# A change to a kernel

A Trainium2 kernel in Tile for eight cores. Each change is traced through the code before it is run; then its result is given, and at the end why.

## The inputs

From the reference program:

~~~python
D_MODEL = 1024
BATCH = 1
SEQ = 1024
DEPTH = 2
N_MIXERS = 2
PLE_DIM = 256
FFN_HIDDEN = ((8 * D_MODEL // 3 + 255) // 256) * 256
DA_HEADS = 8
DA_HEAD_DIM = D_MODEL // (2 * DA_HEADS)
Q_BLOCK = 128
NA_HEADS = 16
NA_HEAD_DIM = D_MODEL // NA_HEADS
GRID_W = 64
NA_KR = 8
NA_KC = 16
NORM_EPS = 1e-6
SUBLN_EPS = 1e-5
kernel_name = "hybrid_diffattn_natten_encoder"
_drawn_inputs = setup_float32
def setup_float32(seed: int = 0) -> dict:
    key = jax.random.key(0)
    ks = jax.random.split(key, 24)
    n_a = (DEPTH + 1) // 2
    n_b = DEPTH // 2
    D, F = D_MODEL, FFN_HIDDEN
    f32 = jnp.float32
    def nrm(k, shape, scale):
        return jax.random.normal(k, shape, f32) * scale
    return {
        "x": nrm(ks[0], (BATCH, SEQ, D), 1.0),
        "p": nrm(ks[1], (DEPTH, BATCH, SEQ, PLE_DIM), 1.0),
        "norm_mix": 1.0 + nrm(ks[2], (DEPTH, D), 0.05),
        "norm_ffn": 1.0 + nrm(ks[3], (DEPTH, D), 0.05),
        "norm_ple": 1.0 + nrm(ks[4], (DEPTH, D), 0.05),
        "norm_final": 1.0 + nrm(ks[5], (D,), 0.05),
        "da_w_qkv": nrm(ks[6], (n_a, D, 3 * D), D ** -0.5),
        "da_w_o": nrm(ks[7], (n_a, D, D), D ** -0.5),
        "da_lambda_q1": nrm(ks[8], (n_a, DA_HEAD_DIM), 0.1),
        "da_lambda_k1": nrm(ks[9], (n_a, DA_HEAD_DIM), 0.1),
        "da_lambda_q2": nrm(ks[10], (n_a, DA_HEAD_DIM), 0.1),
        "da_lambda_k2": nrm(ks[11], (n_a, DA_HEAD_DIM), 0.1),
        "da_subln": 1.0 + nrm(ks[12], (n_a, 2 * DA_HEAD_DIM), 0.05),
        "na_w_qkv": nrm(ks[13], (n_b, D, 3 * D), D ** -0.5),
        "na_b_qkv": nrm(ks[14], (n_b, 3 * D), 0.02),
        "na_rpb": nrm(ks[15], (n_b, NA_HEADS, 2 * NA_KR - 1, 2 * NA_KC - 1), 0.5),
        "na_w_o": nrm(ks[16], (n_b, D, D), D ** -0.5),
        "ffn_w_gate": nrm(ks[17], (DEPTH, D, F), D ** -0.5),
        "ffn_w_up": nrm(ks[18], (DEPTH, D, F), D ** -0.5),
        "ffn_w_down": nrm(ks[19], (DEPTH, F, D), F ** -0.5),
        "ple_w_proj": nrm(ks[20], (DEPTH, PLE_DIM, D), PLE_DIM ** -0.5),
        "ple_w_gate": nrm(ks[21], (DEPTH, D, D), D ** -0.5),
    }
def setup_float32(seed=0):
    import zlib
    import numpy as np
    out = dict(_drawn_inputs(seed))
    spreads = {}
    factors = {'norm_ple': 6.074, 'da_lambda_k1': 8.0, 'da_lambda_q2': 8.0, 'na_b_qkv': 4.336}
    for name, (base, spread) in spreads.items():
        noise = np.random.default_rng([zlib.crc32(name.encode()), seed]).standard_normal(out[name].shape)
        drawn = base * np.exp(spread * noise) if base else spread * noise
        out[name] = __import__('jax').numpy.asarray(drawn.astype(out[name].dtype))
    for name, factor in factors.items():
        out[name] = (out[name] * factor).astype(out[name].dtype)
    return out
def setup_inputs():
    return {k: jnp.asarray(v).astype(jnp.bfloat16) for k, v in setup_float32(0).items()}
~~~

## The kernel

This version passes the check below.

~~~python
import math
from contextlib import ExitStack
import numpy as np
import ml_dtypes
import concourse.bass as bass
from concourse import mybir
BF = mybir.dt.bfloat16
F32 = mybir.dt.float32
AF = mybir.ActivationFunctionType
ALU = mybir.AluOpType
AX = mybir.AxisListType
ALL8 = ("core_a", "core_b", "hbm")
GROUPS = [list(range(8))]
D = 1024
FF = 2816
def input_shard_spec():
    return {
        "x": (None, ALL8, None),
        "p": (None, None, ALL8, None),
        "na_rpb": (None, ALL8, None, None),
    }
def _consts():
    bf = ml_dtypes.bfloat16
    ident = np.eye(128, dtype=np.float32).astype(bf)
    pos = np.arange(1024)
    hi = (pos // 128 * 128).astype(np.float32)
    lo = (pos % 128).astype(np.float32)
    one = np.ones(1024, np.float32)
    qpos = np.stack([0 * one, hi, lo, one, one])
    qpos = np.stack([qpos, qpos], 1).astype(bf)
    kpos = np.zeros((8, 5, 2, 2, 1024), np.float32)
    corr = np.zeros((8, 128, 128), np.float32)
    d = np.arange(128)
    for c in range(8):
        s8 = 8.0 * 2.0 ** (-(c + 1))
        left = np.stack([-s8 * one, -s8 * one, s8 * hi, s8 * lo])
        kpos[c, 0] = 1.0
        kpos[c, 1:, 0] = left[:, None, :]
        kpos[c, 1:, 1] = -left[:, None, :]
        corr[c] = -2.0 * s8 * np.maximum(d[None, :] - d[:, None], 0)
    cols = np.arange(64)
    cs = np.clip(cols - 8, 0, 48)
    ok = (cols[None, :] >= cs[:, None]) & (cols[None, :] < cs[:, None] + 16)
    mask = np.where(ok, 0.0, -1e30).astype(np.float32)
    mask = np.concatenate([mask[::-1], mask[::-1]], 0)
    flip = np.zeros((128, 128), np.float32)
    for hh in range(2):
        for i in range(64):
            flip[hh * 64 + i, hh * 64 + 63 - i] = 1.0
    ident = np.stack([ident, flip.astype(bf)])
    return ident, qpos, kpos.astype(bf), corr.astype(bf), mask.astype(bf)
def kernel(tc, ins, outs):
    nc = tc.nc
    out = outs[0]
    ident_np, qpos_np, kpos_np, corr_np, mask_np = _consts()
    ident_d = nc.inline_tensor(ident_np, name="c_ident")
    qpos_d = nc.inline_tensor(qpos_np, name="c_qpos")
    kpos_d = nc.inline_tensor(kpos_np, name="c_kpos")
    corr_d = nc.inline_tensor(corr_np, name="c_corr")
    mask_d = nc.inline_tensor(mask_np, name="c_mask")
    rpb_pad = nc.dram_tensor("rpb_pad", [30, 128], BF)
    lam_init = 0.8 - 0.6 * math.exp(0.0)
    V, S, G, T, Y = nc.vector, nc.scalar, nc.gpsimd, nc.tensor, nc.sync
    x = ins["x"]
    PSUM = bass.MemoryType.PSUM
    es = ExitStack()
    ET = mybir.EngineType
    ORD = {ET.PE, ET.Activation, ET.DVE, ET.Pool, ET.SP}
    const = es.enter_context(tc.tile_pool(name="const", bufs=1))
    wpool = es.enter_context(tc.tile_pool(name="w", bufs=13))
    acts = es.enter_context(tc.tile_pool(name="acts", bufs=1))
    idf = const.tile([128, 2, 128], BF, name="idf")
    ident, flip = idf[:, 0, :], idf[:, 1, :]
    gnat = [const.tile([n, 128], BF, name=f"gnat{n}") for n in (16, 32)]
    gT = const.tile([128, 3, 2, 8], F32, name="gT")
    neghalf = const.tile([128, 2], F32, name="neghalf")
    G.memset(neghalf[:], -0.5)
    neglam = const.tile([128, 1], F32, name="neglam")
    subl = const.tile([128, 1], F32, name="subl")
    h = acts.tile([128, D], F32, name="h")
    hb = acts.tile([128, D], BF, name="hb")
    hT = acts.tile([128, 8, 128], BF, name="hT")
    xown = acts.tile([128, D], BF, name="xown")
    pps = acts.tile([128, 2, 256], BF, name="pps")
    pT = acts.tile([128, 2, 2, 128], BF, name="pT")
    pp = acts.tile([128, 2, D], BF, name="pp")
    recv = acts.tile([128, 8, 128], BF, name="recv")
    send = acts.tile([128, 8, 128], BF, name="send")
    recv2 = acts.tile([128, 8, 128], BF, name="recv2")
    send2 = acts.tile([128, 8, 128], BF, name="send2")
    aT = acts.tile([128, 22, 128], BF, name="aT")
    gfin = acts.tile([128, D], BF, name="gfin")
    wq1 = acts.tile([128, 8, 3, 128], BF, name="wq1")
    bias = acts.tile([128, 15, 64], BF, name="bias")
    bq = acts.tile([128, 3], F32, name="bq")
    def std(src2d):
        nk = src2d.shape[0] // 128
        def load(gate):
            t = wpool.tile([128, nk, 1024], BF, name="wt", tag="w")
            if gate is not None:
                G.tensor_copy(t[0:1, 0, 0:1], gate)
            Y.dma_start(out=t[:], in_=src2d.rearrange("(k p) c -> p k c", p=128))
            return t
        return load
    def gu_load(layer, c):
        gsrc = ins["ffn_w_gate"][layer].rearrange("(k p) f -> p k f", p=128)
        usrc = ins["ffn_w_up"][layer].rearrange("(k p) f -> p k f", p=128)
        def load(gate):
            t = wpool.tile([128, 8, 512], BF, name="gu", tag="w")
            if gate is not None:
                G.tensor_copy(t[0:1, 0, 0:1], gate)
                G.tensor_copy(t[0:1, 0, 256:257], gate)
            Y.dma_start(out=t[:, :, 0:256], in_=gsrc[:, :, c * 256:(c + 1) * 256])
            Y.dma_start(out=t[:, :, 256:512], in_=usrc[:, :, c * 256:(c + 1) * 256])
            return t
        return load
    def wp_load(gate):
        t = wpool.tile([128, 2, 2, 1024], BF, name="wpt", tag="w")
        Y.dma_start(out=t[:], in_=ins["ple_w_proj"].rearrange("l (k p) c -> p l k c", p=128))
        return t
    plan = [wp_load]
    for layer in range(2):
        w_o = ins["da_w_o"][0] if layer == 0 else ins["na_w_o"][0]
        plan += [std(w_o[i * 512:(i + 1) * 512, :]) for i in range(2)]
        plan += [gu_load(layer, c) for c in range(11)]
        plan += [std(ins["ffn_w_down"][layer, i * 512:min(i * 512 + 512, FF), :]) for i in range(6)]
        plan += [std(ins["ple_w_gate"][layer, i * 512:(i + 1) * 512, :]) for i in range(2)]
    issued = []
    def issue_to(n, gate=None):
        while len(issued) < n:
            issued.append(plan[len(issued)](gate))
            gate = None
    def weight(i):
        issue_to(i + 1)
        return issued[i]
    def rstd(pool, ss, n, eps, tag):
        r = pool.tile([128, n], F32, name=f"rs_{tag}")
        ms = pool.tile([128, n], F32, name=f"ms_{tag}")
        G.tensor_scalar(ms[:], ss, eps, None, ALU.add)
        G.tensor_tensor(r[:], ms[:], neghalf[:, 0:n], ALU.pow)
        return r
    PIECES = [(0, 1), (1, 3), (3, 5), (5, 8)]
    A2A = "R P S F -> S P R F"
    def opened(dsts, n):
        stack = ExitStack()
        cc = stack.enter_context(tc.collective(replica_groups=GROUPS, shared_outs=[d[:] for d in dsts], sems=n))
        return cc, stack
    def alltoall(cc, stack, dst, src):
        cc.remote_dma_broadcast_einops(dst[:], src[:], remote_sem=cc.sems[0], rearrange=A2A)
        cc.wait_inc(cc.sems[0], 16, acquire=[dst[:]])
        stack.close()
    def at(tiles, k, pieces=None):
        for (a, b), t in zip(pieces or PIECES, tiles):
            if k < b:
                return t[:, :, k - a, :]
    def fold(w, a0, a1, layer, eng=None):
        for k in range(8):
            w2 = w[:, k, a0:a1, :].rearrange("p a c -> p (a c)")
            (eng or V).tensor_scalar(w2, w2, gT[:, 0, layer, k:k + 1], None, ALU.mult)
    with tc.tile_pool(name="l0", bufs=1) as l0, \
         tc.tile_pool(name="ps0", bufs=2, space=PSUM) as ps0:
        Q = l0.tile([128, 2, 1024], BF, name="Q")
        K = l0.tile([128, 2, 2, 1024], BF, name="K")
        Vt = l0.tile([128, 8, 132], BF, name="Vt")
        corr = l0.tile([128, 128], BF, name="corr")
        negm = l0.tile([128, 8, 2], BF, name="negm")
        mx = l0.tile([128, 8, 2, 2], F32, name="mx")
        def unit_a(j, i):
            qt, m, hf = 2 * j + (i // 2) % 2, i % 2, i // 4
            e = (qt + 1) * 128
            lo, hi = hf * 512, (hf + 1) * 512
            if j == 0 and i % 3 == 2:
                sa = ps0.tile([128, 512], F32, name="sa", tag="tp", bufs=1)
            else:
                sa = ps0.tile([128, 512], F32, name="sa", tag="sa")
            lhs = Q[0:69, m, qt * 128:e]
            if e < hi:
                b = max(e, lo)
                T.matmul(sa[:, b - lo:512], lhs, K[0:69, 1, m, b:hi], start=True, stop=True)
            if e > lo:
                b = min(e, hi)
                diag = lo < e <= hi
                T.matmul(sa[:, 0:b - lo], lhs, K[0:69, 0, m, lo:b], start=True, stop=not diag)
                if diag:
                    T.matmul(sa[:, b - lo - 128:b - lo], ident, corr[:], start=False, stop=True)
            V.tensor_reduce(mx[:, qt, m, hf:hf + 1], sa[:], AX.X, ALU.max)
        def finish_a(j, red=True):
            if red:
                V.tensor_reduce(negm[:, 2 * j:2 * j + 2, :], mx[:, 2 * j:2 * j + 2], AX.X, ALU.max, negate=True)
            pm = ps0.tile([128, 2, 2, 128], F32, name="pm", tag="tp", bufs=1)
            for m in range(2):
                for q2 in range(2):
                    T.matmul(pm[64:65, m, q2, :], negm[:, 2 * j + q2, m:m + 1], ident, start=True, stop=True)
            S.copy(Q[64:65, :, j * 256:(j + 1) * 256], pm[64:65].rearrange("p m a b -> p m (a b)"))
        with tc.tile_pool(name="l0a", bufs=1) as l0a:
            wq = l0a.tile([128, 8, 3, 128], BF, name="wq")
            xA = [l0a.tile([128, 8, b - a, 128], BF, name=f"xA{a}") for a, b in PIECES]
            xn = l0a.tile([128, D], BF, name="xn")
            ss = l0a.tile([128, 2], F32, name="ss")
            sub_row = l0a.tile([1, 128], BF, name="sub_row")
            lam4 = l0a.tile([128, 4, 64], BF, name="lam4")
            brow = l0a.tile([3, 128], BF, name="brow")
            msk = l0.tile([128, 64], BF, name="msk")
            rp = l0.tile([30, 128], BF, name="rp")
            tab = l0.tile([128, 15, 64], BF, name="tab")
            wsrc = ins["da_w_qkv"][0].rearrange("(k p) c -> p k c", p=128)
            def ld_wq(j):
                q, me = (S, pid_s) if j < 2 else (Y, pid)
                q.dma_start(out=wq[:, :, j, :], in_=wsrc[:, :, bass.ds(me * 128 + j * 1024, 128)])
            with tc.manual_schedule(engines=ORD):
                cc, stack = opened(xA, 4)
                V.memset(ss[:], 0.0)
                S.activation(ss[:], ss[:], AF.Square)
                Y.dma_start(out=xown[:], in_=x[0, :, :])
                Y.dma_start(out=ident, in_=ident_d[0])
                Y.dma_start(out=gnat[0][:], in_=ins["norm_mix"][:, :].rearrange("l (k p) -> (l k) p", p=128))
                pid_s = nc.scalar.partition_id()
                ld_wq(0)
                ld_wq(1)
                pid = nc.sync.partition_id()
                S.activation(xn[:, 0:512], xown[:, 0:512], AF.Square, scale=1.0 / 32, accum_out=ss[:, 0:1])
                V.scalar_tensor_tensor(xn[:, 512:1024], xown[:, 512:1024], 1.0 / 1024, xown[:, 512:1024], ALU.mult, ALU.mult,
                                       accum_out=ss[:, 1:2])
                ms = l0a.tile([128, 1], F32, name="msx")
                V.tensor_scalar(ms[:], ss[:, 1:2], ss[:, 0:1], 1e-6, ALU.add, ALU.add)
                rsx = l0a.tile([128, 1], F32, name="rsx")
                G.tensor_tensor(rsx[:], ms[:], neghalf[:, 0:1], ALU.pow)
                tpg = ps0.tile([128, 16], BF, name="tpg", tag="tp", bufs=1)
                T.transpose(tpg[:], gnat[0][:], ident[0:16, 0:16])
                S.copy(gT[:, 0].rearrange("p l k -> p (l k)"), tpg[:])
                wm = ps0.tile([128, 512], F32, name="wm", tag="tp", bufs=1)
                def warm_x(n):
                    for i in range(n):
                        T.matmul(wm[:, 0:256], ident, xown[:, 0:256], start=True, stop=True)
                warm_x(4)
                for i, (a, b) in enumerate(PIECES):
                    cs = slice(a * 128, b * 128)
                    V.tensor_scalar(xn[:, cs], xown[:, cs], rsx[:], None, ALU.mult)
                    tpx = ps0.tile([128, b - a, 128], BF, name=f"tpx{i}", tag=("po", "po", "sa", "sa")[i])
                    for k in range(a, b):
                        T.transpose(tpx[:, k - a, :], xn[:, k * 128:(k + 1) * 128], ident)
                    if i == 1:
                        S.copy(hT[:, a:b, :], tpx[:])
                    else:
                        V.tensor_copy(hT[:, a:b, :], tpx[:])
                    cc.remote_dma_broadcast_einops(xA[i][:], hT[:, a:b, :], remote_sem=cc.sems[i],
                                                   repeat="R p k t -> S p R k t")
                for i in range(4):
                    cc.wait_inc(cc.sems[i], 16, acquire=[xA[i][:]])
                stack.close()
                V.memset(wq[0:1, 0, 2, 0:1], 0.0)
                ld_wq(2)
                Y.dma_start(out=Q[64:69, :, :], in_=qpos_d[:, :, :])
                Y.dma_start(out=K[64:69, :, :, :], in_=kpos_d[bass.ds(pid, 1)].squeeze(0))
                Y.dma_start(out=corr[:], in_=corr_d[bass.ds(pid, 1)].squeeze(0))
                Y.dma_start(out=sub_row[:], in_=ins["da_subln"][:, :])
                for i, nm in enumerate(("da_lambda_q1", "da_lambda_k1", "da_lambda_q2", "da_lambda_k2")):
                    Y.dma_start(out=lam4[:, i, :], in_=ins[nm][0].partition_broadcast(128))
                Y.dma_start(out=pps[:], in_=ins["p"][:, 0, :, :].rearrange("l t c -> t l c"))
                Y.dma_start(out=msk[:], in_=mask_d[:, :])
                for j in range(3):
                    Y.dma_start(out=brow[j:j + 1, :], in_=ins["na_b_qkv"][:, bass.ds(pid * 128 + j * 1024, 128)])
                for i, nm in enumerate(("norm_ffn", "norm_ple")):
                    Y.dma_start(out=gnat[1][i * 16:(i + 1) * 16, :],
                                in_=ins[nm][:, :].rearrange("l (k p) -> (l k) p", p=128))
                Y.dma_start(out=flip, in_=ident_d[1])
                issue_to(3)
                w1src = ins["na_w_qkv"][0].rearrange("(k p) c -> p k c", p=128)
                for j in range(3):
                    Y.dma_start(out=wq1[:, :, j, :], in_=w1src[:, :, bass.ds(pid * 128 + j * 1024, 128)])
                Y.dma_start(out=gfin[:], in_=ins["norm_final"][:].partition_broadcast(128))
                issue_to(11)
                warm_x(6)
                pqs = {}
                for n in range(2):
                    pqs[0, n] = ps0.tile([128, 512], F32, name="pq", tag="sb", bufs=3)
                for n in range(2):
                    pqs[1, n] = ps0.tile([128, 512], F32, name="pk", tag="po")
                def mm_qk(j, n, i):
                    for k in range(*PIECES[i]):
                        T.matmul(pqs[j, n][:], wq[:, k, j, :], at(xA, k)[:, n * 4:(n + 1) * 4, :],
                                 start=(k == 0), stop=(k == 7))
                def ev_q(n):
                    cs = slice(n * 512, (n + 1) * 512)
                    for m in range(2):
                        S.copy(Q[0:64, m, cs], pqs[0, n][m * 64:(m + 1) * 64, :])
                def ev_k(n):
                    cs = slice(n * 512, (n + 1) * 512)
                    V.tensor_copy(K[0:64, 0, 0, cs], pqs[1, n][0:64, :])
                    S.copy(K[0:64, 0, 1, cs], pqs[1, n][64:128, :])
                def dup_k(n):
                    cs = slice(n * 512, (n + 1) * 512)
                    for m in range(2):
                        V.tensor_copy(K[0:64, 1, m, cs], K[0:64, 0, m, cs])
                pvs = {}
                def mm_v(tt):
                    n = tt // 4
                    if tt % 4 == 0:
                        pvs[n] = ps0.tile([128, 4, 128], F32, name="pv", tag="sb", bufs=3)
                    for k in range(8):
                        T.matmul(pvs[n][:, tt % 4, :], at(xA, k)[:, tt, :], wq[:, k, 2, :],
                                 start=(k == 0), stop=(k == 7))
                    if tt % 4 == 3:
                        S.copy(Vt[:, n * 4:(n + 1) * 4, 0:128], pvs[n][:])
                V.memset(Vt[:, :, 128:129], 1.0)
                fold(wq, 0, 2, 0)
                for i in range(3):
                    for j, n in ((0, 0), (1, 0), (1, 1), (0, 1)):
                        mm_qk(j, n, i)
                fold(wq, 2, 3, 0)
                mm_qk(0, 0, 3)
                ev_q(0)
                mm_qk(1, 0, 3)
                ev_k(0)
                dup_k(0)
                mm_qk(1, 1, 3)
                ev_k(1)
                mm_qk(0, 1, 3)
                unit_a(0, 0)
                unit_a(0, 1)
                dup_k(1)
                ev_q(1)
                unit_a(0, 2)
                for i in range(5):
                    mm_v(i)
                    unit_a(0, 3 + i)
                V.tensor_reduce(negm[:, 0:2, :], mx[:, 0:2], AX.X, ALU.max, negate=True)
                mm_v(5)
                mm_v(6)
                finish_a(0, False)
                unit_a(1, 0)
                mm_v(7)
                unit_a(1, 1)
                ldot = l0a.tile([128, 2, 64], F32, name="ldot")
                lsum = l0a.tile([128, 2], F32, name="lsum")
                l4 = lam4[:].rearrange("p (a b) d -> p a b d", b=2)
                V.tensor_tensor(ldot[:], l4[:, :, 0, :], l4[:, :, 1, :], ALU.mult)
                V.tensor_reduce(lsum[:], ldot[:], AX.X, ALU.add)
                lexp = l0a.tile([128, 2], F32, name="lexp")
                S.activation(lexp[:], lsum[:], AF.Exp)
                V.tensor_tensor(neglam[:], lexp[:, 1:2], lexp[:, 0:1], ALU.subtract)
                V.tensor_scalar(neglam[:], neglam[:], -lam_init, None, ALU.add)
                tpg2 = ps0.tile([128, 32], BF, name="tpg2", tag="tp", bufs=1)
                T.transpose(tpg2[:], gnat[1][:], ident[0:32, 0:32])
                S.copy(gT[:, 1:3].rearrange("p a l k -> p (a l k)"), tpg2[:])
                tpsb = ps0.tile([128, 8], BF, name="tpsb", tag="tp", bufs=1)
                T.transpose(tpsb[:, 0:1], sub_row[:], ident[0:1, 0:1])
                T.transpose(tpsb[:, 4:7], brow[:], ident[0:3, 0:3])
                S.activation(subl[:], tpsb[:, 0:1], AF.Copy, scale=1.0 - lam_init)
                V.tensor_copy(bq[:], tpsb[:, 4:7])
                V.tensor_scalar(bq[:, 0:1], bq[:, 0:1], 0.125, None, ALU.mult)
                G.memset(rp[:], 0.0)
                G.dma_start(out=rp[:, 48:79], in_=ins["na_rpb"][0].rearrange("h a b -> (h a) b"))
                G.dma_start(out=rpb_pad[:, :], in_=rp[:])
                for hh in range(2):
                    G.dma_start(out=tab[hh * 64:(hh + 1) * 64],
                                in_=bass.AP(rpb_pad, hh * 15 * 128, [[1, 64], [128, 15], [1, 64]]))
        with tc.tile_pool(name="l0p", bufs=1) as l0p, tc.tile_pool(name="l0s", bufs=3) as l0s:
            PT = [l0p.tile([128, 8, 2, 256], BF, name=f"PT{i}") for i in range(2)]
            def unit_b(j, kt):
                sb = ps0.tile([128, 2, 256], F32, name="sb", tag="sb", bufs=3)
                qa, qb = 2 * j, 2 * j + 1
                ks = slice(kt * 128, (kt + 1) * 128)
                q0 = j * 256
                for m in range(2):
                    o = sb[:, m, :]
                    KL, KR = K[0:69, 0, m, ks], K[0:69, 1, m, ks]
                    if kt > qb:
                        T.matmul(o, KR, Q[0:69, m, q0:q0 + 256], start=True, stop=True)
                    elif kt < qa:
                        T.matmul(o, KL, Q[0:69, m, q0:q0 + 256], start=True, stop=True)
                    elif kt == qa:
                        T.matmul(o, KL, Q[0:69, m, q0:q0 + 256], start=True, stop=False)
                        T.matmul(o[:, 0:128], corr[:], ident, start=False, stop=True)
                    else:
                        T.matmul(o[:, 0:128], KR, Q[0:69, m, q0:q0 + 128], start=True, stop=True)
                        T.matmul(o[:, 128:256], KL, Q[0:69, m, q0 + 128:q0 + 256], start=True, stop=False)
                        T.matmul(o[:, 128:256], corr[:], ident, start=False, stop=True)
                S.activation(PT[j % 2][:, kt], sb[:], AF.Exp, scale=0.125)
            pos = {}
            def av_start(j):
                for q2 in range(2):
                    if j < 3:
                        po = ps0.tile([128, 2, 132], F32, name="po", tag="po")
                        pos[j, q2] = [po[:, m, :] for m in range(2)]
                    else:
                        pos[j, q2] = [ps0.tile([128, 132], F32, name=f"po{m}", tag=("sa", "po")[q2])[:] for m in range(2)]
            def av_mm(j, q2, m, kt):
                T.matmul(pos[j, q2][m][:, 0:129], PT[j % 2][:, kt, m, q2 * 128:(q2 + 1) * 128], Vt[:, kt, 0:129],
                         start=(kt == 0), stop=(kt == 7))
            st = {}
            def fin(j, i, q2s=(0, 1)):
                late = j >= 2
                if i == 0 and q2s[0] == 0:
                    st["r"] = l0s.tile([128, 2, 2], F32, name="r")
                    st["o2"] = l0s.tile([128, 2, 128], F32, name="o2")
                    st["o1"] = l0s.tile([128, 2, 129], F32, name="o1")
                    V.memset(st["o1"][:, :, 128:129], (128 * 1e-5) ** 0.5)
                    st["oss"] = l0s.tile([128, 2], F32, name="oss")
                    st["rs"] = l0s.tile([128, 2], F32, name="rs")
                    st["on"] = l0s.tile([128, 2, 129], BF, name="on")
                r, o2, o1, oss, rs, on = (st[k] for k in ("r", "o2", "o1", "oss", "rs", "on"))
                if i == 4:
                    c = slice(q2s[0], q2s[-1] + 1)
                    G.tensor_tensor(rs[:, c], oss[:, c], neghalf[:, 0:len(q2s)], ALU.pow)
                for q2 in q2s:
                    if i == 0:
                        for m in range(2):
                            V.reciprocal(r[:, q2, m:m + 1], pos[j, q2][m][:, 128:129])
                    if i == 1:
                        V.tensor_scalar(o2[:, q2, :], pos[j, q2][1][:, 0:128], r[:, q2, 1:2], neglam[:], ALU.mult, ALU.mult)
                    if i == 2:
                        V.scalar_tensor_tensor(o1[:, q2, 0:128], pos[j, q2][0][:, 0:128], r[:, q2, 0:1], o2[:, q2, :], ALU.mult, ALU.add)
                    if i == 3:
                        if j == 2:
                            V.scalar_tensor_tensor(on[:, q2, :], o1[:, q2, :], 1.0 / 128, o1[:, q2, :], ALU.mult, ALU.mult,
                                                   accum_out=oss[:, q2:q2 + 1])
                        else:
                            S.activation(on[:, q2, :], o1[:, q2, :], AF.Square, scale=128 ** -0.5, accum_out=oss[:, q2:q2 + 1])
                    if i == 5:
                        V.tensor_scalar(on[:, q2, 0:128], o1[:, q2, 0:128], rs[:, q2:q2 + 1], None, ALU.mult)
                if i == 6:
                    tpo = ps0.tile([128, len(q2s), 128], BF, name="tpo", tag="tp", bufs=1)
                    for q2 in q2s:
                        T.transpose(tpo[:, q2 - q2s[0], :], on[:, q2, 0:128], ident)
                    dst = send[:, 2 * j + q2s[0]:2 * j + q2s[-1] + 1, :]
                    if late:
                        V.tensor_scalar(dst, tpo[:], subl[:], None, ALU.mult)
                    else:
                        S.activation(dst, tpo[:], AF.Copy, scale=subl[:])
            def av_tail(j, i):
                if i == 0:
                    for q2 in range(2):
                        av_mm(j, q2, 0, 7)
                for kt in range(8):
                    av_mm(j, i, 1, kt)
            FIN = {2: (0, 1), 3: (2,), 4: (3,), 5: (4,), 6: (5,), 7: (6,)}
            def periods():
                for j in range(3):
                    for i in range(8):
                        unit_b(j, i)
                        if i < 6:
                            unit_a(j + 1, i + 2)
                        elif j < 2:
                            unit_a(j + 2, i - 6)
                        if i == 5:
                            V.tensor_reduce(negm[:, 2 * j + 2:2 * j + 4, :], mx[:, 2 * j + 2:2 * j + 4], AX.X, ALU.max, negate=True)
                        if j > 0 and i < 2:
                            av_tail(j - 1, i)
                        if j > 0:
                            for f in FIN.get(i, ()):
                                fin(j - 1, f)
                        if i == 6:
                            finish_a(j + 1, False)
                        if i == 4:
                            av_start(j)
                        if i >= 4:
                            for kt in ((0, 1), (2, 3), (4, 5), (6,))[i - 4]:
                                for q2 in range(2):
                                    av_mm(j, q2, 0, kt)
            def pt_tr(l):
                tpp = ps0.tile([128, 2, 128], BF, name="tpp", tag="tp", bufs=1)
                for k in range(2):
                    T.transpose(tpp[:, k, :], pps[:, l, k * 128:(k + 1) * 128], ident)
                V.tensor_copy(pT[:, l], tpp[:])
            def pp_mm(l, n):
                ppp = ps0.tile([128, 512], F32, name="ppp", tag="sb", bufs=3)
                for k in range(2):
                    T.matmul(ppp[:], pT[:, l, k, :], wp[:, l, k, n * 512:(n + 1) * 512], start=(k == 0), stop=(k == 1))
                S.activation(pp[:, l, n * 512:(n + 1) * 512], ppp[:], AF.Copy, scale=0.5)
            def warm0(n):
                wt = ps0.tile([128, 512], F32, name="warm0", tag="sb", bufs=3)
                for i in range(n):
                    T.matmul(wt[:], ident, xown[:, 0:512], start=True, stop=True)
            wp = weight(0)
            cc, stack = opened([recv], 1)
            with tc.manual_schedule(engines=ORD):
                periods()
                for i in range(8):
                    unit_b(3, i)
                    if i < 2:
                        av_tail(2, i)
                    for f in FIN.get(i, ()):
                        fin(2, f)
                    if i in (2, 3):
                        pt_tr(i - 2)
                    if i == 2:
                        av_start(3)
                    if i >= 2:
                        for m in range(2):
                            av_mm(3, 0, m, i - 2)
                    if i >= 5:
                        for kt in (2 * i - 10, 2 * i - 9):
                            for m in range(2):
                                av_mm(3, 1, m, kt)
                for q2 in range(2):
                    for kt in (6, 7):
                        for m in range(2):
                            av_mm(3, q2, m, kt)
                for q2 in range(2):
                    for f in range(4):
                        fin(3, f, (q2,))
                    fin(3, 4, (q2,))
                for n in range(3):
                    pp_mm(n // 2, n % 2)
                warm0(3)
                for q2 in range(2):
                    for f in (5, 6):
                        fin(3, f, (q2,))
                pp_mm(1, 1)
                warm0(8)
                fold(wq1, 0, 3, 1)
                V.tensor_tensor(bias[:], tab[:], msk[:].unsqueeze(1).to_broadcast([128, 15, 64]), ALU.add)
    alltoall(cc, stack, recv, send)
    with tc.manual_schedule(engines=ORD):
        issue_to(13, gate=recv[0:1, 0, 0:1])
    ps = es.enter_context(tc.tile_pool(name="ps2", bufs=3, space=PSUM))
    wk = es.enter_context(tc.tile_pool(name="wk", bufs=2))
    def tr_half(src_bf, hf, gi, layer):
        tp = ps.tile([128, 4, 128], BF, name="tph", tag="tp")
        for k in range(4):
            kk = hf * 4 + k
            T.transpose(tp[:, k, :], src_bf[:, kk * 128:(kk + 1) * 128], ident)
        V.tensor_tensor(hT[:, hf * 4:(hf + 1) * 4, :], tp[:],
                        gT[:, gi, layer, hf * 4:(hf + 1) * 4].unsqueeze(2).to_broadcast([128, 4, 128]), ALU.mult)
    def warm(n):
        wt = ps.tile([128, 512], F32, name="warm", tag="tp")
        for i in range(n):
            T.matmul(wt[:], ident, xown[:, 0:512], start=True, stop=True)
    def half(n):
        return slice(n * 512, (n + 1) * 512)
    def sq_half(ss2, n, scale):
        junk = wk.tile([128, 512], BF, name="junk2")
        S.activation(junk[:], hb[:, half(n)], AF.Square, scale=scale, accum_out=ss2[:, n:n + 1])
    def rstd2(ss2, eps, tag):
        ms = wk.tile([128, 1], F32, name="ms")
        V.tensor_scalar(ms[:], ss2[:, 1:2], ss2[:, 0:1], eps, ALU.add, ALU.add)
        r = wk.tile([128, 1], F32, name=f"rs_{tag}")
        G.tensor_tensor(r[:], ms[:], neghalf[:, 0:1], ALU.pow)
        return ms, r
    def residual(lhs, nk, wts, resid, gi, layer):
        ss2 = wk.tile([128, 2], F32, name="ss2")
        prs = [ps.tile([128, 512], F32, name="pr", tag="acc", bufs=2) for n in range(2)]
        both = nk - 6 if nk > 8 else 0
        def mm(n, k):
            T.matmul(prs[n][:], lhs(k), wts(k, half(n)), start=(k == 0), stop=(k == nk - 1))
        for k in range(both):
            for n in range(2):
                mm(n, k)
        for n in range(2):
            cut = nk - 3 if n else nk
            for k in range(both, cut):
                mm(n, k)
            if n:
                tr_half(hb, 0, gi, layer)
                for k in range(cut, nk):
                    mm(n, k)
            V.tensor_tensor(hb[:, half(n)], prs[n][:], resid[:, half(n)], ALU.add)
            sq_half(ss2, n, 1.0 / 16)
        tr_half(hb, 1, gi, layer)
        ms, rh = rstd2(ss2, 4e-6, "b")
        return prs, ms, rh
    def update_h(prs, resid):
        for n in range(2):
            V.tensor_tensor(h[:, half(n)], prs[n][:], resid[:, half(n)], ALU.add)
    P1C = [(i * 256, (i + 1) * 256) for i in range(4)]
    def block_tail(layer, mixT, resid, pre):
        base = 1 + 21 * layer
        wo = [weight(base + i) for i in range(2)]
        with tc.manual_schedule(engines=ORD):
            if layer:
                warm(10)
            prs, ms, rh = residual(lambda k: mixT[:, k, :], 8, lambda k, cs: wo[k // 4][:, k % 4, cs], resid, 1, layer)
            r2 = wk.tile([128, 1], F32, name="r2h")
            V.reciprocal(r2[:], ms[:])
            update_h(prs, resid)
        for c0 in range(0, 11, 2):
            cc = [c for c in (c0, c0 + 1) if c < 11]
            gu = [weight(base + 2 + c) for c in cc]
            pgs = [ps.tile([128, 512], F32, name="pg", tag="mm") for c in cc]
            order = [(i, k) for kh in (0, 4) for i in range(len(cc)) for k in range(kh, kh + 4)] if c0 == 0 else \
                    [(i, k) for i in range(len(cc)) for k in range(8)]
            for i, k in order:
                T.matmul(pgs[i][:], hT[:, k, :], gu[i][:, k, :], start=(k == 0), stop=(k == 7))
            for i, c in enumerate(cc):
                pg = pgs[i]
                th = wk.tile([128, 256], F32, name="th")
                S.activation(th[:], pg[:, 0:256], AF.Tanh, scale=rh[:])
                gs = wk.tile([128, 256], F32, name="gs")
                V.scalar_tensor_tensor(gs[:], th[:], 1.0, pg[:, 0:256], ALU.add, ALU.mult)
                a = wk.tile([128, 256], BF, name="a")
                V.scalar_tensor_tensor(a[:], gs[:], r2[:], pg[:, 256:512], ALU.mult, ALU.mult)
                tpa = ps.tile([128, 2, 128], BF, name="tpa", tag="tp")
                for q in range(2):
                    T.transpose(tpa[:, q, :], a[:, q * 128:(q + 1) * 128], ident)
                S.activation(aT[:, 2 * c:2 * c + 2, :], tpa[:], AF.Copy, scale=2.0)
        wd = [weight(base + 13 + i) for i in range(6)]
        hq = wk.tile([128, D], F32, name="hq", bufs=1)
        V.tensor_tensor(hq[:], h[:], pp[:, layer, :], ALU.add)
        cc = pre()
        region = ExitStack()
        region.enter_context(tc.manual_schedule(engines=ORD))
        prs, ms, rh = residual(lambda k: aT[:, k, :], 22, lambda k, cs: wd[k // 4][:, k % 4, cs], h, 2, layer)
        for n in range(2):
            V.tensor_tensor(h[:, half(n)], prs[n][:], hq[:, half(n)], ALU.add)
        wg = [weight(base + 19 + i) for i in range(2)]
        pzs = [ps.tile([128, 512], F32, name="pz", tag="mm") for n in range(2)]
        for kh, n in ((0, 0), (0, 1), (1, 0), (1, 1)):
            for k in range(kh * 4, kh * 4 + 4):
                T.matmul(pzs[n][:], hT[:, k, :], wg[k // 4][:, k % 4, half(n)], start=(k == 0), stop=(k == 7))
        ss3 = wk.tile([128, 3], F32, name="ss3")
        tz = wk.tile([128, D], BF, name="tz", bufs=1)
        gz = wk.tile([128, D], BF, name="gz", bufs=1)
        new = hb if layer == 0 else h
        parts = ((0, 512), (512, 768), (768, 1024)) if layer else P1C
        def gate_act(i):
            a, b = parts[i]
            n = a // 512
            S.activation(tz[:, a:b], pzs[n][:, a - n * 512:b - n * 512], AF.Tanh, scale=rh[:])
            V.tensor_tensor(gz[:, a:b], tz[:, a:b], pp[:, layer, a:b], ALU.mult)
            V.tensor_tensor(new[:, a:b], gz[:, a:b], h[:, a:b], ALU.add)
        def gate_sq(i):
            a, b = parts[i]
            S.activation(tz[:, a:b], new[:, a:b], AF.Square, scale=1.0 / 32, accum_out=ss3[:, i:i + 1])
        def add_ms():
            V.tensor_scalar(ms[:], ss3[:, 1:2], ss3[:, 0:1], 1e-6, ALU.add, ALU.add)
        ms = wk.tile([128, 1], F32, name="ms")
        if layer == 0:
            for i in range(4):
                gate_act(i)
            def rest():
                for i in range(2):
                    S.activation(tz[:, half(i)], new[:, half(i)], AF.Square, scale=1.0 / 32, accum_out=ss3[:, i:i + 1])
                ms2 = wk.tile([128, 1], F32, name="ms2")
                V.tensor_scalar(ms2[:], ss3[:, 1:2], ss3[:, 0:1], 1e-6, ALU.add, ALU.add)
                rs = wk.tile([128, 1], F32, name="rs_m")
                G.tensor_tensor(rs[:], ms2[:], neghalf[:, 0:1], ALU.pow)
                return rs
            def update():
                for n in range(2):
                    V.tensor_tensor(h[:, half(n)], gz[:, half(n)], h[:, half(n)], ALU.add)
            return rest, update, region, cc
        gate_act(0)
        gate_sq(0)
        gate_act(1)
        gate_act(2)
        gate_sq(1)
        gate_sq(2)
        add_ms()
        if layer == 1:
            return ms, ss3, region, cc
    with tc.tile_pool(name="l1", bufs=1) as l1, tc.tile_pool(name="l1s", bufs=5) as l1s:
        P1 = [(0, 2), (2, 4), (4, 6), (6, 8)]
        hA = [l1.tile([128, 8, b - a, 128], BF, name=f"hA{a}") for a, b in P1]
        rsA = l1.tile([128, 8, 129], F32, name="rsA")
        rsS = l1.tile([128, 129], F32, name="rsS")
        ones = l1.tile([128, 128], BF, name="ones")
        G.memset(ones[:], 1.0)
        rest, update, region, (cc, stack) = block_tail(0, recv, xown, lambda: opened(hA + [rsA], 5))
        issue_to(25)
        bflat = bias[:].rearrange("p a b -> p (a b)")
        if True:
            for i, (a, b) in enumerate(P1):
                tpx = ps.tile([128, 2, 128], BF, name="tpx", tag="tp")
                for k in range(a, b):
                    T.transpose(tpx[:, k - a, :], hb[:, k * 128:(k + 1) * 128], ident)
                S.copy(hT[:, a:b, :], tpx[:])
                cc.remote_dma_broadcast_einops(hA[i][:], hT[:, a:b, :], remote_sem=cc.sems[i],
                                               repeat="R p k t -> S p R k t")
            warm(8)
            rs = rest()
            rhi = l1.tile([128, 2], BF, name="rhi")
            V.tensor_copy(rhi[:, 0:1], rs[:])
            V.tensor_tensor(rhi[:, 1:2], rs[:], rhi[:, 0:1], ALU.subtract)
            rhf = l1.tile([128, 2], F32, name="rhf")
            V.tensor_copy(rhf[:], rhi[:])
            dhl = l1.tile([128, 2, 128], BF, name="dhl")
            for i in range(2):
                V.tensor_scalar(dhl[:, i, :], ident, rhf[:, i:i + 1], None, ALU.mult)
            prs = ps.tile([128, 128], F32, name="prs", tag="tp")
            for i in range(2):
                T.matmul(prs[:], ones[:], dhl[:, i, :], start=(i == 0), stop=(i == 1))
            V.tensor_copy(rsS[:, 0:128], prs[:])
            V.tensor_copy(rsS[:, 128:129], rs[:])
            cc.remote_dma_broadcast_einops(rsA[:], rsS[:], remote_sem=cc.sems[4], repeat="R p f -> S p R f")
            for i in range(4):
                cc.wait_inc(cc.sems[i], 16, acquire=[hA[i][:]])
            cc.wait_inc(cc.sems[4], 16, acquire=[rsA[:]])
            stack.close()
        update()
        QB = l1.tile([128, 16, 2, 64], BF, name="QB")
        V.memset(QB[:], 0.0)
        issue_to(34, gate=hA[3][0:1, 0, 0, 0:1])
        KT = l1.tile([128, 1024], BF, name="KT")
        pqs = [ps.tile([128, 512], F32, name="pq1", tag="mm") for n in range(2)]
        pks = [ps.tile([128, 512], F32, name="pk1", tag="acc", bufs=2) for n in range(2)]
        for a, b in P1:
            for n in range(2):
                rr = slice(n * 4, (n + 1) * 4)
                for j, p in ((0, pqs[n]), (1, pks[n])):
                    for k in range(a, b):
                        T.matmul(p[:], wq1[:, k, j, :], at(hA, k, P1)[:, rr, :], start=(k == 0), stop=(k == 7))
        for n in range(2):
            rr = slice(n * 4, (n + 1) * 4)
            tqk = wk.tile([128, D], F32, name="hq", bufs=1) if n == 0 else l1.tile([128, D], F32, name="tqk")
            tq, tk = tqk[:, 0:512], tqk[:, 512:1024]
            V.tensor_tensor(tq.rearrange("p (r t) -> p r t", t=128), pqs[n][:].rearrange("p (r t) -> p r t", t=128), rsA[:, rr, 0:128], ALU.mult)
            for hh in range(2):
                hs = slice(hh * 64, (hh + 1) * 64)
                S.activation(QB[hs, n * 8:(n + 1) * 8, hh, :], tq[hs, :].rearrange("p (a b) -> p a b", b=64),
                             AF.Identity, bias=bq[hs, 0:1], scale=0.125)
            V.tensor_tensor(tk.rearrange("p (r t) -> p r t", t=128), pks[n][:].rearrange("p (r t) -> p r t", t=128), rsA[:, rr, 0:128], ALU.mult)
            V.tensor_scalar(KT[:, n * 512:(n + 1) * 512], tk, bq[:, 1:2], None, ALU.add)
        VE = l1.tile([128, 8, 128], BF, name="VE")
        VO = l1.tile([128, 8, 128], BF, name="VO")
        def make_v(t4):
            pv = ps.tile([128, 4, 128], F32, name="pv1", tag="tp")
            for t in range(4):
                tt = t4 * 4 + t
                for k in range(8):
                    T.matmul(pv[:, t, :], at(hA, k, P1)[:, tt, :], wq1[:, k, 2, :], start=(k == 0), stop=(k == 7))
            t0 = t4 * 4
            V.tensor_tensor(VE[:, t0:t0 + 4, :], pv[:], rsA[:, t0:t0 + 4, 128:129].to_broadcast([128, 4, 128]), ALU.mult)
            V.tensor_copy(VO[0:64, t0:t0 + 4, :], VE[64:128, t0:t0 + 4, :])
            if t4 == 0:
                V.tensor_copy(VO[64:128, 0:3, :], VE[0:64, 1:4, :])
            else:
                V.tensor_copy(VO[64:128, 3:7, :], VE[0:64, 4:8, :])
        cc, stack = opened([recv2], 1)
        s2 = send2[:].rearrange("p a b -> p (a b)")
        sps, Ps, sms, PTs, po = {}, {}, {}, {}, {}
        def first(r):
            return min(max(r - 4, 0), 8)
        def st_s(r):
            r0 = first(r)
            ro = (r0 - r + 7) * 64
            sp = ps.tile([128, 512], F32, name="sp", tag="mm")
            T.matmul(sp[:], QB[:, r].rearrange("p a b -> p (a b)"), KT[:, r0 * 64:r0 * 64 + 512], start=True, stop=False)
            T.matmul(sp[:], flip, bflat[:, ro:ro + 512], start=False, stop=True)
            nm = l1s.tile([128, 1], F32, name="nm")
            V.tensor_reduce(nm[:], sp[:], AX.X, ALU.max, negate=True)
            nms[r], sps[r] = nm, sp
        nms = {}
        def st_e(r):
            Ps[r] = l1s.tile([128, 512], BF, name="P")
            sms[r] = l1s.tile([128, 1], F32, name="sm")
            S.activation(Ps[r][:], sps[r][:], AF.Exp, bias=nms[r][:], accum_out=sms[r][:])
        dgs = {}
        def st_d(r):
            ri_ = l1s.tile([128, 1], F32, name="rinv")
            V.reciprocal(ri_[:], sms[r][:])
            dgs[r] = l1s.tile([128, 128], BF, name="dg")
            G.tensor_scalar(dgs[r][:], ident, ri_[:], None, ALU.mult)
        pts = {}
        def st_t(r):
            pts[r] = ps.tile([128, 4, 128], F32, name="ptp", tag="tp")
            for c in range(4):
                T.matmul(pts[r][:, c, :], Ps[r][:, c * 128:(c + 1) * 128], dgs[r][:], start=True, stop=True)
        def st_c(r):
            PTs[r] = l1s.tile([128, 4, 128], BF, name="PTs")
            if r % 5 in (1, 3):
                V.tensor_copy(PTs[r][:], pts[r][:])
            else:
                S.copy(PTs[r][:], pts[r][:])
        def st_av(r):
            r0 = first(r)
            r8, ri = r // 8, r % 8
            if ri == 0:
                po[r8] = ps.tile([128, 512], F32, name="po1", tag="acc", bufs=2)
            for hh in range(2):
                hs = slice(hh * 64, (hh + 1) * 64)
                for c in range(4):
                    vv = VE[:, r0 // 2 + c, hs] if r0 % 2 == 0 else VO[:, (r0 - 1) // 2 + c, hs]
                    T.matmul(po[r8][hs, ri * 64:(ri + 1) * 64], vv, PTs[r][:, c, hs], start=(c == 0), stop=(c == 3))
            if ri == 7:
                V.tensor_scalar(s2[:, r8 * 512:(r8 + 1) * 512], po[r8][:], bq[:, 2:3], None, ALU.add)
        for i in range(22):
            if i < 16:
                st_s(i)
            if i < 2:
                make_v(i)
            if 0 <= i - 1 < 16:
                st_d(i - 1)
            if 0 <= i - 3 < 16:
                st_t(i - 3)
                st_c(i - 3)
            if i < 16:
                st_e(i)
            if 0 <= i - 5 < 16:
                st_av(i - 5)
        region.close()
        alltoall(cc, stack, recv2, send2)
    fin_p = es.enter_context(tc.tile_pool(name="fin", bufs=1))
    of = fin_p.tile([128, 2, 512], BF, name="of")
    o3 = out[0].rearrange("(r p) f -> p r f", p=128)
    oall = [fin_p.tile([128, 8, 512], BF, name=f"oall{n}") for n in range(2)]
    ms, ss3, region, (cc, stack) = block_tail(1, recv2, h, lambda: opened(oall, 2))
    hg = fin_p.tile([128, D], F32, name="hg")
    V.tensor_tensor(hg[:, 0:512], h[:, 0:512], gfin[:, 0:512], ALU.mult)
    ms2 = wk.tile([128, 1], F32, name="ms2")
    V.tensor_scalar(ms2[:], ss3[:, 2:3], ms[:], None, ALU.add)
    rs = wk.tile([128, 1], F32, name="rs_z")
    G.tensor_tensor(rs[:], ms2[:], neghalf[:, 0:1], ALU.pow)
    V.tensor_tensor(hg[:, 512:1024], h[:, 512:1024], gfin[:, 512:1024], ALU.mult)
    V.tensor_scalar(of[:, 0, :], hg[:, half(0)], rs[:], None, ALU.mult)
    S.activation(of[:, 1, :], hg[:, half(1)], AF.Copy, scale=rs[:])
    region.close()
    for n in range(2):
        cc.remote_dma_broadcast_einops(oall[n][:], of[:, n, :], remote_sem=cc.sems[n], repeat="R p f -> S p R f")
    for n in range(2):
        cc.wait_inc(cc.sems[n], 16, acquire=[oall[n][:]])
    stack.close()
    for n in range(2):
        nc.sync.dma_start(out=o3[:, :, half(n)], in_=oall[n][:])
    es.close()
~~~

## The check

Each version is built for the chip and then run in the instruction-level simulator with its race detector on. The run must end, and the outputs must be finite and agree with the reference within bounds. A version can fail by a data race, a semaphore race, a deadlock, NaN or inf, wrong values, a read of memory that it has not written, or a refusal by the build. The simulator fills memory that was never written with NaN and refuses most reads of bytes that still belong to an earlier tile. Tile gives a tile its slot at its first write; tiles of one tag take their slots in the order in which the code first writes them, while other ready work may be reordered; a deadlock over slots is found when the kernel is built.

## Change 1, to the kernel above

~~~diff
--- before.py
+++ after.py
@@ -197,9 +197,9 @@
             xA = [l0a.tile([128, 8, b - a, 128], BF, name=f"xA{a}") for a, b in PIECES]
             xn = l0a.tile([128, D], BF, name="xn")
             ss = l0a.tile([128, 2], F32, name="ss")
-            sub_row = l0a.tile([1, 128], BF, name="sub_row")
+            sub_row = l0.tile([1, 128], BF, name="sub_row")
             lam4 = l0a.tile([128, 4, 64], BF, name="lam4")
-            brow = l0a.tile([3, 128], BF, name="brow")
+            brow = l0.tile([3, 128], BF, name="brow")
             msk = l0.tile([128, 64], BF, name="msk")
             rp = l0.tile([30, 128], BF, name="rp")
             tab = l0.tile([128, 15, 64], BF, name="tab")
@@ -340,15 +340,6 @@
                 S.activation(lexp[:], lsum[:], AF.Exp)
                 V.tensor_tensor(neglam[:], lexp[:, 1:2], lexp[:, 0:1], ALU.subtract)
                 V.tensor_scalar(neglam[:], neglam[:], -lam_init, None, ALU.add)
-                tpg2 = ps0.tile([128, 32], BF, name="tpg2", tag="tp", bufs=1)
-                T.transpose(tpg2[:], gnat[1][:], ident[0:32, 0:32])
-                S.copy(gT[:, 1:3].rearrange("p a l k -> p (a l k)"), tpg2[:])
-                tpsb = ps0.tile([128, 8], BF, name="tpsb", tag="tp", bufs=1)
-                T.transpose(tpsb[:, 0:1], sub_row[:], ident[0:1, 0:1])
-                T.transpose(tpsb[:, 4:7], brow[:], ident[0:3, 0:3])
-                S.activation(subl[:], tpsb[:, 0:1], AF.Copy, scale=1.0 - lam_init)
-                V.tensor_copy(bq[:], tpsb[:, 4:7])
-                V.tensor_scalar(bq[:, 0:1], bq[:, 0:1], 0.125, None, ALU.mult)
                 G.memset(rp[:], 0.0)
                 G.dma_start(out=rp[:, 48:79], in_=ins["na_rpb"][0].rearrange("h a b -> (h a) b"))
                 G.dma_start(out=rpb_pad[:, :], in_=rp[:])
@@ -407,7 +398,11 @@
                     if i == 0:
                         for m in range(2):
                             V.reciprocal(r[:, q2, m:m + 1], pos[j, q2][m][:, 128:129])
-                    if i == 1:
+                    if i == 1 and q2 == 1 and j < 3:
+                        r2 = l0s.tile([128, 1], F32, name="r2")
+                        V.tensor_scalar(r2[:], r[:, q2, 1:2], neglam[:], None, ALU.mult)
+                        S.activation(o2[:, q2, :], pos[j, q2][1][:, 0:128], AF.Copy, scale=r2[:])
+                    elif i == 1:
                         V.tensor_scalar(o2[:, q2, :], pos[j, q2][1][:, 0:128], r[:, q2, 1:2], neglam[:], ALU.mult, ALU.mult)
                     if i == 2:
                         V.scalar_tensor_tensor(o1[:, q2, 0:128], pos[j, q2][0][:, 0:128], r[:, q2, 0:1], o2[:, q2, :], ALU.mult, ALU.add)
@@ -434,11 +429,24 @@
                         av_mm(j, q2, 0, 7)
                 for kt in range(8):
                     av_mm(j, i, 1, kt)
+            def small():
+                tpg2 = ps0.tile([128, 32], BF, name="tpg2", tag="tp", bufs=1)
+                T.transpose(tpg2[:], gnat[1][:], ident[0:32, 0:32])
+                S.copy(gT[:, 1:3].rearrange("p a l k -> p (a l k)"), tpg2[:])
+                tpsb = ps0.tile([128, 8], BF, name="tpsb", tag="tp", bufs=1)
+                T.transpose(tpsb[:, 0:1], sub_row[:], ident[0:1, 0:1])
+                T.transpose(tpsb[:, 4:7], brow[:], ident[0:3, 0:3])
+                S.activation(subl[:], tpsb[:, 0:1], AF.Copy, scale=1.0 - lam_init)
+                V.tensor_copy(bq[:], tpsb[:, 4:7])
+                V.tensor_scalar(bq[:, 0:1], bq[:, 0:1], 0.125, None, ALU.mult)
             FIN = {2: (0, 1), 3: (2,), 4: (3,), 5: (4,), 6: (5,), 7: (6,)}
             def periods():
                 for j in range(3):
                     for i in range(8):
                         unit_b(j, i)
+                        if j > 0:
+                            for f in FIN.get(i, ()):
+                                fin(j - 1, f)
                         if i < 6:
                             unit_a(j + 1, i + 2)
                         elif j < 2:
@@ -447,9 +455,8 @@
                             V.tensor_reduce(negm[:, 2 * j + 2:2 * j + 4, :], mx[:, 2 * j + 2:2 * j + 4], AX.X, ALU.max, negate=True)
                         if j > 0 and i < 2:
                             av_tail(j - 1, i)
-                        if j > 0:
-                            for f in FIN.get(i, ()):
-                                fin(j - 1, f)
+                        if j == 0 and i == 3:
+                            small()
                         if i == 6:
                             finish_a(j + 1, False)
                         if i == 4:
~~~

### Trace

1. Hunks in order.
 - `sub_row` ([1,128] BF) and `brow` ([3,128] BF) move from pool `l0a` to pool `l0`.
 - Nine lines are cut from the end of the first region: the tiles `tpg2` and `tpsb` (tag "tp", one slot), and the writes of `gT[:, 1:3]`, `subl` and `bq`.
 - In `fin`, step 1 for `q2 == 1`, `j < 3` becomes a product into a new tile `r2` (pool `l0s`) and a ScalarE Copy from PSUM into `o2[:, 1, :]`.
 - `small()` holds the nine cut lines.
 - In `periods`, `fin(j - 1, f)` now comes straight after `unit_b`, before `unit_a` and `av_tail`.
 - `small()` is called at j=0, i=3.

2. Lifetime of the moved tiles. Does `small()` read memory of a closed pool? It runs inside the `l0p`/`l0s` block, after `l0a` has closed, when `PT` may take the `l0a` bytes. `sub_row` and `brow` now belong to `l0`, which is open until after that block. `gnat[1]`, `ident`, `gT` and `subl` are in `const`, and `bq` is in `acts`. The writers keep their names and come earlier: `Y.dma_start(out=sub_row[:], ...)`, three DMAs into `brow[j:j + 1, :]`, and two into `gnat[1][i * 16:(i + 1) * 16, :]`, covering all 32 rows. Every byte read by the three transposes is written.

3. Space. The weights take 13 × 8192 = 106496 bytes, `acts` about 40400 and `const` about 1300. `l0` was about 17100 and gains 512. In the second block `l0p` adds 16384 and `l0s` about 8200, with `r2` included. The sum is about 190 kB, well below the 208 KiB that the Trainium skill, on its SBUF page, gives as usable. In the first block the two tiles only change pool.

4. Consumers of the delayed values. Who reads `subl`, `gT[:, 1:3]` and `bq` first?
 - `subl` is read in `fin(j, 6)`; the first call is `fin(0, 6)` at j=1, i=7, and `small()` stands at j=0, i=3.
 - `gT` index 1 or 2 is read in `tr_half`, called by `residual`, after the exchange. The folds use `gT[:, 0]`, whose write stays in the first region.
 - `bq` is read only in layer 1.
 - `neglam` keeps its lines in the first region.
 No reader precedes its writer.

5. The "tp" slot, with one buffer. The order of first writes is now: the pm of `finish_a(0)` in the first region; then at j=0 i=3 tpg2 and tpsb; at i=6 the pm of `finish_a(1)`; at j=1 i=6 the pm of `finish_a(2)`; at i=7 the tpo of `fin(0, 6)`. Can a holder be released only by something behind its successor? tpg2 is released by `S.copy(gT[:, 1:3]...)`, written before the tpsb transposes. tpsb is released by `S.activation(subl...)` and `V.tensor_copy(bq...)`, both written before the pm. The pm is released by the `S.copy(Q[64:65...])` within `finish_a`. The extra `unit_a` use of "tp" needs `j == 0`, and all of `unit_a(0, ...)` lies in the first region. Every wait points backward in written order, so the ordered queues have no cycle here.

6. The moved `fin` calls, j=1 by hand.
 - i=0: `unit_b(1,0)`, no FIN entry, `unit_a(2,2)`, `av_tail(0,0)`.
 - i=1: `unit_b`, `unit_a(2,3)`, `av_tail(0,1)`.
 - i=2: `unit_b`, then `fin(0,0)` and `fin(0,1)`, then `unit_a(2,4)`.
 - i=3: `fin(0,2)`. i=4: `fin(0,3)`, then `av_start(1)` and its first `av_mm`.
 Does `fin` get ahead of the matmuls it reads? `av_tail` ends at i=1 and FIN starts at 2, so no. Does `av_start(1)` take the "po" slots too early? The last reader of the old `pos` is `fin(0,2)` at i=3. At i=7, `fin(0,6)` goes before `unit_a(3,1)`; both precede nothing they need from each other, because tpo uses "tp" and sa uses "sa". Last trip j=2: `fin(1, ...)` has the same pattern.

7. The last group. The unchanged loop over `unit_b(3, i)` calls `fin(2, f)` at i=2, before `av_start(3)`. Since j=2 is below 3, it takes the new ScalarE path. `pos[3,0]` uses tag "sa" and is written from i=2; `pos[3,1]` uses "po" and is first written at i=5, after `fin(2,2)` at i=3. The "sa" tiles of `unit_a` have their last reduction earlier. The calls `fin(3, f, (q2,))` have j=3 and fall to `elif i == 1`, the old line.

8. The new arithmetic. Old: pos·r·neglam. New: r2 = `r[:, 1, 1:2]`·neglam, then pos·r2: the same product apart from the order of rounding, in fp32. `r[:, 1, 1:2]` is written by `V.reciprocal` in step 0. Between that VectorE write and the VectorE read of r there is a true dependency. The Trainium skill warns on its VectorE page that the pipeline drain does not protect such a read; the orders come from Tile's tracking of the tiles, as these are ordinary tile accesses, not a critical section. The split into `if ... elif` leaves `if i == 2` separate, so no step is skipped.

9. Operands. `AF.Copy` with a [128,1] fp32 pointer scale from SBUF computes scale·in; ScalarE may read fp32 PSUM and write SBUF fp32. `neglam[:]` is a [128,1] pointer scalar. All operands start at partition 0, so the hazard of VectorE inputs in different quadrants does not arise. Is `r2` defined each time? Each call that uses it allocates it, with three slots under its own tag and one reader, the Copy, in the same call.

10. Bank sharing. Can ScalarE read the `pos[j,1]` bank while VectorE reads it, which the Trainium skill's PSUM page calls a collision? The VectorE reads of that bank are the two reciprocals, before r2, and the step 2 `scalar_tensor_tensor`, which needs `o2[:, 1, :]` from the Copy. So the data chain alone gives reciprocal, r2, Copy, step 2. VectorE work for q2=0 is on another tile and bank. tpsb is read by both ScalarE and VectorE; both are tracked accesses of one PSUM tile, and Tile serializes a same-bank pair of two engines within a tile.

11. Queue cycle with the new ScalarE step. At i=2 ScalarE has the exp of `unit_b(j,2)`, then the Copy waiting on VectorE, whose reciprocals wait on the `av_tail` matmuls of i=1. Those matmuls need exps of the previous period, earlier on ScalarE. Later PE work waits for later exps, which stand behind the Copy, yet the Copy needs none of that PE work. No cycle forms.

12. Weighing. The riskiest new access is the read of `sub_row` and `brow` after `l0a` has closed, closed by `sub_row = l0.tile(...)` and `brow = l0.tile(...)`. The next is the ScalarE read of the "po" bank, closed by the chain through `r2` and `o2`. No printed line gives a fault, so the forecast is that the version will pass.

Verdict before the run: it passes the check (chance of passing: 91 in 100).

### Result

The version passed the check.

## Why change 1 passed

A near version deadlocked:

~~~text
concourse.bass_interp.DeadlockException: Deadlock detected!
Tile sb_509 (needed by I-510, InstMatmult from kernel.py::360) is waiting for a slot of tag 'sb' (without tag= or offset=, a tile's tag is its name) of pool 'ps0' (bufs=3); all of that tag's slots are held by sb_480, sb_490, sb_502.
If the tiles on a line above must be live at the same time, raise bufs= for their tag or give some of them another tag.
Core 0, ins I-467, BassTilePoolBoundary (release boundary of pool l0a) from kernel.py::195 deadlocked waiting for instruction I-520, InstMatmult from kernel.py::437 to complete in instruction I-467
[cut]
~~~

From that version to this one:

~~~diff
--- before.py
+++ after.py
@@ -198,7 +198,7 @@
             xn = l0a.tile([128, D], BF, name="xn")
             ss = l0a.tile([128, 2], F32, name="ss")
-            sub_row = l0a.tile([1, 128], BF, name="sub_row")
+            sub_row = l0.tile([1, 128], BF, name="sub_row")
             lam4 = l0a.tile([128, 4, 64], BF, name="lam4")
-            brow = l0a.tile([3, 128], BF, name="brow")
+            brow = l0.tile([3, 128], BF, name="brow")
             msk = l0.tile([128, 64], BF, name="msk")
             rp = l0.tile([30, 128], BF, name="rp")
~~~

The riskiest move is `small()`: it runs at j=0, i=3, after the `l0a` block has closed, and transposes `sub_row` and `brow`. The lines `sub_row = l0.tile(...)` and `brow = l0.tile(...)` keep it right, because `l0` stays open through the whole second block and `small()` then reads nothing of `l0a`.

The near version differs only in those two tiles, which it leaves in `l0a`. Its message says that I-467, the release boundary of `l0a`, waits for the matmul I-520 from `kernel.py::437`; counted from the hunk headers, that line is `T.transpose(tpsb[:, 0:1], sub_row[:], ident[0:1, 0:1])` in `small()`. I-510 waits for an `sb` slot while all three are held. That fits the code: `unit_b(0, 0)` to `unit_b(0, 2)` take three slots, `unit_b(0, 3)` asks for a fourth, and `small()` is written after it.

The slots are freed by `S.activation(PT[j % 2][:, kt], sb[:], AF.Exp, ...)`. The printed part of the message does not show what holds that write. `PT` is the only tile of the pools opened after `l0a` that is written by then, so it is the one that can wait for the bytes of `l0a`. So the boundary waits for a transpose that stands behind matmuls needing the boundary.

Tile makes the release of a tile depend on all its accessors; the message shows the release of `l0a` waiting for one of them. In the kernel before the change the transposes stood inside the `l0a` block, before any `unit_b`.

The trace in hindsight. The forecast was right. Step 2 decided it: it picked the lifetime of the two tiles and closed it with `l0.tile`. It treated the danger as a read of closed memory; the near run shows that the danger is a deadlock at the release of `l0a`, which steps 5 and 11 did not weigh among their cycles.

Step 10 is false in "the data chain alone gives reciprocal, r2": `r2` reads only `r[:, q2, 1:2]`, so the m=0 reciprocal is not in that chain. VectorE's queue order and Tile's same-bank serialization cover it.

The space total of step 3, about 190 kB, recounts. The pass settles the ScalarE doubts for the simulator only; the chip was not run.

To carry over. When instructions are moved past the end of a pool's block, list every tile they touch from that pool: its release waits for them, and if work queued ahead of them in a `manual_schedule` order needs the released bytes, the build deadlocks.
